# Start-up reordered: the first modulation's shift and scale pieces, the float32 copy of h moved to the Vector engine, and the order of the first up-projection tiles

A Trainium2 kernel in raw Bass, reviewed for correctness before it was run.

## The reference

~~~python
import jax, jax.numpy as jnp
from jax import lax
import numpy as np
D_MODEL = 1024
BATCH = 1
SEQ = 512
DEPTH = 1
CHUNK = 64
HEAD_DIM = 64
SB_HEADS = 8
FOX_HEADS = 8
SB_WIDTH = SB_HEADS * HEAD_DIM
FOX_WIDTH = FOX_HEADS * HEAD_DIM
MIX_WIDTH = SB_WIDTH + FOX_WIDTH
FFN_HIDDEN = 2816
Q_BLOCK = 128
N_SUBLAYERS = 3
EPS = 1e-6
IN_COLS = 3 * SB_WIDTH + 4 * FOX_WIDTH + FOX_HEADS
kernel_name = 'hybrid_stickbreak_forgetting_macaron_block'
def rmsnorm(x, g):
    xf = x.astype(jnp.float32)
    y = xf * lax.rsqrt(jnp.mean(xf * xf, axis=-1, keepdims=True) + EPS)
    return (y * g.astype(jnp.float32)).astype(x.dtype)
def modulate(x, g, shift, scale):
    return rmsnorm(x, g) * (1.0 + scale[:, None, :]) + shift[:, None, :]
def swiglu(h, w_up, w_down):
    gate, up = jnp.split(h @ w_up, 2, axis=-1)
    return (jax.nn.silu(gate) * up) @ w_down
def _to_blocks(a):
    b, s = a.shape[:2]
    return jnp.moveaxis(a.reshape(b, s // Q_BLOCK, Q_BLOCK, *a.shape[2:]), 1, 0)
def _from_blocks(o):
    o = jnp.moveaxis(o, 0, 1)
    b, nb, qb, h, dh = o.shape
    return o.reshape(b, nb * qb, h, dh)
def stick_breaking_attention(q, k, v):
    s_len = q.shape[1]
    scale = HEAD_DIM ** -0.5
    kf = k.astype(jnp.float32)
    vf = v.astype(jnp.float32)
    key_pos = jnp.arange(s_len)
    def block(args):
        q_blk, t0 = args
        z = jnp.einsum('bqhd,bkhd->bhqk', q_blk.astype(jnp.float32), kf) * scale
        q_pos = t0 + jnp.arange(Q_BLOCK)
        strict = key_pos[None, :] < q_pos[:, None]
        log_beta = jax.nn.log_sigmoid(z)
        log_keep = jnp.where(strict, log_beta - z, 0.0)
        suffix = lax.cumsum(log_keep, axis=3, reverse=True) - log_keep
        w = jnp.where(strict, jnp.exp(log_beta + suffix), 0.0)
        return jnp.einsum('bhqk,bkhd->bqhd', w, vf)
    t0s = jnp.arange(s_len // Q_BLOCK, dtype=jnp.int32) * Q_BLOCK
    o = lax.map(block, (_to_blocks(q), t0s))
    return _from_blocks(o).astype(v.dtype)
def forgetting_attention(q, k, v, log_f_cum):
    s_len = q.shape[1]
    scale = HEAD_DIM ** -0.5
    kf = k.astype(jnp.float32)
    vf = v.astype(jnp.float32)
    key_pos = jnp.arange(s_len)
    f_keys = jnp.moveaxis(log_f_cum, 1, 2)
    def block(args):
        q_blk, f_q, t0 = args
        z = jnp.einsum('bqhd,bkhd->bhqk', q_blk.astype(jnp.float32), kf) * scale
        z = z + jnp.moveaxis(f_q, 1, 2)[..., None] - f_keys[:, :, None, :]
        q_pos = t0 + jnp.arange(Q_BLOCK)
        causal = key_pos[None, :] <= q_pos[:, None]
        p = jax.nn.softmax(jnp.where(causal, z, -jnp.inf), axis=-1)
        return jnp.einsum('bhqk,bkhd->bqhd', p, vf)
    t0s = jnp.arange(s_len // Q_BLOCK, dtype=jnp.int32) * Q_BLOCK
    o = lax.map(block, (_to_blocks(q), _to_blocks(log_f_cum), t0s))
    return _from_blocks(o).astype(v.dtype)
def setup_inputs(seed: int = 0) -> dict:
    key = jax.random.key(seed)
    ks = jax.random.split(key, 24)
    f32 = jnp.float32
    def nrm(k, shape, s):
        return jax.random.normal(k, shape, f32) * s
    def gain(k, shape):
        return 1.0 + 0.05 * jax.random.normal(k, shape, f32)
    d = D_MODEL
    return {
        'x': jax.random.normal(ks[0], (BATCH, SEQ, d), f32),
        'c': jax.random.normal(ks[1], (BATCH, d), f32),
        'w_ada': nrm(ks[2], (DEPTH, d, 3 * N_SUBLAYERS * d), 0.5 * d ** -0.5),
        'b_ada': nrm(ks[3], (DEPTH, 3 * N_SUBLAYERS * d), 0.02),
        'g_ffn1': gain(ks[4], (DEPTH, d)),
        'w_ffn1_up': nrm(ks[5], (DEPTH, d, 2 * FFN_HIDDEN), d ** -0.5),
        'w_ffn1_down': nrm(ks[6], (DEPTH, FFN_HIDDEN, d), FFN_HIDDEN ** -0.5),
        'g_mix': gain(ks[7], (DEPTH, d)),
        'w_in': nrm(ks[8], (DEPTH, d, IN_COLS), d ** -0.5),
        'b_forget': 2.0 + 0.5 * jax.random.normal(ks[9], (DEPTH, FOX_HEADS), f32),
        'g_fox_q': gain(ks[10], (DEPTH, HEAD_DIM)),
        'g_fox_k': gain(ks[11], (DEPTH, HEAD_DIM)),
        'g_sb_out': gain(ks[12], (DEPTH, SB_WIDTH)),
        'g_fox_out': gain(ks[13], (DEPTH, FOX_WIDTH)),
        'w_out': nrm(ks[14], (DEPTH, MIX_WIDTH, d), MIX_WIDTH ** -0.5),
        'g_ffn2': gain(ks[15], (DEPTH, d)),
        'w_ffn2_up': nrm(ks[16], (DEPTH, d, 2 * FFN_HIDDEN), d ** -0.5),
        'w_ffn2_down': nrm(ks[17], (DEPTH, FFN_HIDDEN, d), FFN_HIDDEN ** -0.5),
        'g_final': gain(ks[18], (d,)),
    }
def reference(x, c, w_ada, b_ada, g_ffn1, w_ffn1_up, w_ffn1_down, g_mix, w_in, b_forget,
              g_fox_q, g_fox_k, g_sb_out, g_fox_out, w_out, g_ffn2, w_ffn2_up, w_ffn2_down,
              g_final):
    b, s, _ = x.shape
    cond = jax.nn.silu(c)
    split_pts = [3 * SB_WIDTH, 3 * SB_WIDTH + 3 * FOX_WIDTH, 3 * SB_WIDTH + 4 * FOX_WIDTH]
    for l in range(DEPTH):
        ada = (cond @ w_ada[l] + b_ada[l]).reshape(b, N_SUBLAYERS, 3, D_MODEL)
        shift, scale, gate = ada[:, :, 0], ada[:, :, 1], ada[:, :, 2]
        h = modulate(x, g_ffn1[l], shift[:, 0], scale[:, 0])
        x = x + 0.5 * gate[:, 0][:, None, :] * swiglu(h, w_ffn1_up[l], w_ffn1_down[l])
        h = modulate(x, g_mix[l], shift[:, 1], scale[:, 1])
        proj = h @ w_in[l]
        sb_qkv, fox_qkv, fox_gate, f_logit = jnp.split(proj, split_pts, axis=-1)
        sb_q, sb_k, sb_v = [t.reshape(b, s, SB_HEADS, HEAD_DIM) for t in jnp.split(sb_qkv, 3, axis=-1)]
        fx_q, fx_k, fx_v = [t.reshape(b, s, FOX_HEADS, HEAD_DIM) for t in jnp.split(fox_qkv, 3, axis=-1)]
        fx_q = rmsnorm(fx_q, g_fox_q[l])
        fx_k = rmsnorm(fx_k, g_fox_k[l])
        log_f = jax.nn.log_sigmoid(f_logit.astype(jnp.float32) + b_forget[l].astype(jnp.float32))
        log_f_cum = jnp.cumsum(log_f, axis=1)
        o_sb = stick_breaking_attention(sb_q, sb_k, sb_v)
        o_fx = forgetting_attention(fx_q, fx_k, fx_v, log_f_cum)
        o_sb = rmsnorm(o_sb, g_sb_out[l].reshape(SB_HEADS, HEAD_DIM)).reshape(b, s, SB_WIDTH)
        o_fx = rmsnorm(o_fx, g_fox_out[l].reshape(FOX_HEADS, HEAD_DIM)).reshape(b, s, FOX_WIDTH)
        o_fx = o_fx * jax.nn.sigmoid(fox_gate)
        mix = jnp.concatenate([o_sb, o_fx], axis=-1) @ w_out[l]
        x = x + gate[:, 1][:, None, :] * mix
        h = modulate(x, g_ffn2[l], shift[:, 2], scale[:, 2])
        x = x + 0.5 * gate[:, 2][:, None, :] * swiglu(h, w_ffn2_up[l], w_ffn2_down[l])
    return rmsnorm(x, g_final)
_drawn_inputs = setup_inputs
def setup_inputs(seed=0):
    import zlib
    import numpy as np
    out = dict(_drawn_inputs(seed))
    spreads = {}
    factors = {'g_ffn1': 7.599,
     'g_mix': 3.992,
     'g_fox_q': 8.0,
     'g_fox_k': 8.0,
     'g_sb_out': 27.889,
     'g_fox_out': 42.478,
     'g_ffn2': 7.903}
    for name, (base, spread) in spreads.items():
        noise = np.random.default_rng([zlib.crc32(name.encode()), seed]).standard_normal(out[name].shape)
        drawn = base * np.exp(spread * noise) if base else spread * noise
        out[name] = __import__('jax').numpy.asarray(drawn.astype(out[name].dtype))
    for name, factor in factors.items():
        out[name] = (out[name] * factor).astype(out[name].dtype)
    return out
~~~

## The kernel before

This version passed the check below.

Parts that the change does not touch are left out, as marked.

~~~python
from contextlib import ExitStack
import concourse.bass as bass
from concourse import mybir
ALU = mybir.AluOpType
ACT = mybir.ActivationFunctionType
F32 = mybir.dt.float32
F32R = mybir.dt.float32r
BF16 = mybir.dt.bfloat16
AX_X = mybir.AxisListType.X
EXP_LN_SET = "natural_log_exp_and_others"
P = 128
SEQ = 512
TB = SEQ // P
D = 1024
KC = D // P
FFN = 2816
FC = FFN // P
HD = 64
JOBS = 8
SBJ = 4
EPS = 1e-6
N_IDENT, N_CONSTS = 4, 15
NEG = -(2.0 ** 126)
WS = 1024
DOWN_PARTS = ((0, 8), (8, 8), (16, 6))
NAT_PARTS = ((0, 2), (2, 2), (4, 1), (5, 1)) + tuple((k, 2) for k in range(6, 22, 2))
NADA = 9 * KC
NBLOCK = 9
B_LOOP = 2
XR_BANK = (0, 1, 2, 3, 0, 1, 1, 3)
SCALE_A, SCALE_B, SHIFT_A, SHIFT_B = range(4)
UP_BLOCKS = (FC - 2) // 4
DOWN_CHUNKS = (3, 3, 2, 0)
T_UP1 = 0
T_DOWN1 = T_UP1 + 2 * FC
T_MIX = T_DOWN1 + 3 * KC
N_MIX = 4 * 2 + 2 * JOBS + (JOBS - SBJ)
T_OUT = T_MIX + N_MIX
T_UP2 = T_OUT + KC
T_DOWN2 = T_UP2 + 2 * FC
N_TILES = T_DOWN2 + 2 * len(NAT_PARTS)
RAW = 4
SPLIT = 2
UNITS = (
# ... lines 45 to 50 left out
PT_BLOCKS = 13
ZERO_BLOCK = 11
# ... lines 53 to 61 left out
CHUNKS = chunks()
PERIOD = ("StPaamUdamvbtDTxxLxE", "SmPdaabTvtUtEamxDL")
LAG_STAT, LAG_BANK, LAG_TILE = 4, 1, 5
BEHIND = 18
# ... lines 66 to 212 left out
STEPS, NORMS = mixer_steps()
# ... lines 214 to 216 left out
):
    ctx = ExitStack()
    with ctx:
        def sem(name):
            return ctx.enter_context(nc.semaphore(name))
        slab = ctx.enter_context(nc.sbuf_tensor("slab", [P, 207 * 256], F32))
# ... lines 223 to 297 left out
        gate_row = at("gate_row", [P, 1, D], F32, beyond + 3 * SEQ * 4)
        wf_hi = at("wf_hi", [P, KC * JOBS + P], F32R, beyond + 3 * SEQ * 4)
        wf_lo = at("wf_lo", [P, KC * JOBS + P], F32R, beyond + 3 * SEQ * 4 + 1024)
        wf_raw = at("wf_raw", [P, KC, JOBS], F32, beyond + 3 * SEQ * 4 + 2048)
        assert top[0] <= 207 * 1024
        assert region + 2 * FC * SEQ * 4 + 3 * D * 4 <= beyond + 3 * SEQ * 4
        bank = [ctx.enter_context(nc.psum_tensor(f"bank{i}", [P, SEQ], F32)) for i in range(8)]
        wf_zero = sem("wf_zero")
        piece_in = [[sem(f"piece{p}_in{n}") for n in range(KC // 2)] for p in range(4)]
        nat_sq, nat_ln, nat_rstd, xr_scaled = sem("nat_sq"), sem("nat_ln"), sem("nat_rstd"), sem("xr_scaled")
        xr_turned, xr_ready = sem("xr_turned"), sem("xr_ready")
        row_up, row_kept = sem("row_up"), sem("row_kept")
        first_full = sem("first_full")
        ada_red, amp_done = sem("ada_red"), sem("amp_done")
        rowsel_done, sq_zero = sem("rowsel_done"), sem("sq_zero")
        cond_e, cond_1, cond_r = sem("cond_e"), sem("cond_1"), sem("cond_r")
        vec_zero, vec_in, fbias_in, wf_in = sem("vec_zero"), sem("vec_in"), sem("fbias_in"), sem("wf_in")
        x_in = [sem(f"x_in{tb}") for tb in range(TB)]
        w_in_sem = [sem(f"w_loaded{i}") for i in range(RAW)]
        ada_in = [sem("ada_loaded0"), sem("ada_loaded1")]
        gfin_in = sem("gfin_in")
        consts = sem("consts")
        w_hi_done, w_lo_done, w_used = sem("w_hi_done"), sem("w_lo_done"), sem("w_used")
        vec_turned, vec_cols = sem("vec_turned"), sem("vec_cols")
        cond_ready = sem("cond_ready")
# ... lines 323 to 358 left out
        R_BADA, R_G = 0, (NADA, NADA + KC, NADA + 2 * KC)
        R_GO = NADA + 3 * KC
        R_C = R_GO + JOBS
        R_GQ, R_GK = R_C + KC, R_C + KC + 1
# ... lines 363 to 404 left out
        def _(pool):
# ... lines 406 to 427 left out
            assert made[0] == N_CONSTS
            pool.wait_ge(w_used, T_MIX)
            for n, part in enumerate((v_hi[:, :, :, 1, :], v_lo[:, :, :, 1, :], pt_hi[:, :, ZERO_BLOCK, :],
                                      pt_lo[:, :, ZERO_BLOCK, :], f_cum[:])):
# ... lines 432 to 434 left out
            for half in range(2):
                for n, (k0, nk) in enumerate(NAT_PARTS):
# ... lines 437 to 440 left out
                    g.tensor_tensor(tile, tile, gate_row[:, :, half * 512:(half + 1) * 512]
                                    .broadcast_to([P, nk, 512]), ALU.mult).then_inc(w_gated, 1)
                    pool.wait_ge(w_gated, len(NAT_PARTS) * half + n + 1)
        @block.sync
        def _(sp):
# ... lines 446 to 448 left out
            def load_up(ffn, base, f, j):
                for half in range(2):
                    load_w(base + 2 * f + half, 2 * j + half, tile8(w_raw, 2 * j + half),
                           up_v[ffn][:, :, bass.ds(f * P + half * FFN, P)])
            def load_up_first(n):
                c0 = n // 2 * P + n % 2 * FFN
                sp.dma_start(tile8(w_raw, n), up_v[0][:, :, c0:c0 + P]).then_inc(w_in_sem[n], 16)
            def load_ada(block, k):
                sp.wait_ge(ada_mul, KC * block + k - 1)
                sp.dma_start(ada_w[:, k % 2, :], ada_v[:, k, bass.ds(block * D, D)]).then_inc(ada_in[k % 2], 16)
            def load_piece(p):
                c0 = (p < 2) * D + p % 2 * SEQ
                for n in range(KC // 2):
                    sp.dma_start(ada_first[:, p, 2 * n:2 * n + 2, :], ada_v[:, 2 * n:2 * n + 2, c0:c0 + SEQ])\
                      .then_inc(piece_in[p][n], 16)
            for tb in range(TB):
                sp.dma_start(x_nat[:, tb, :], x[0, tb * P:(tb + 1) * P, :]).then_inc(x_in[tb], 16)
            load_piece(SCALE_A)
            load_piece(SCALE_B)
            load_up_first(0)
            load_piece(SHIFT_A)
            for n in range(1, 4):
                load_up_first(n)
            load_piece(SHIFT_B)
            sp.dma_start(b_f[:], b_forget.rearrange("o h -> h o")).then_inc(fbias_in, 16)
            sp.dma_start(wf_raw[:], in_v[:, :, 7 * 512:7 * 512 + JOBS]).then_inc(wf_in, 16)
            sp.wait_ge(ada_mul, 2 * KC)
            with sp.Fori(0, UP_BLOCKS) as i:
                for q in range(4):
                    load_up(0, T_UP1, 4 * i + 2 + q, q % 2)
                    if q % 2:
                        for k in range(2 * q - 2, 2 * q + 2):
                            load_ada(i + B_LOOP, k)
            with sp.Fori(0, 2) as i:
                for j in range(4):
                    for part, (k0, nk) in enumerate(DOWN_PARTS):
                        t = T_DOWN1 + 3 * j + part
# ... lines 486 to 504 left out
            with sp.Fori(0, 2) as i:
                for n, (k0, nk) in enumerate(NAT_PARTS):
                    load_w(len(NAT_PARTS) * i + T_DOWN2 + n, n % RAW, tile2(w_raw, n % RAW)[:, 0:nk, :],
                           down_v[1][:, k0:k0 + nk, bass.ds(i * 512, 512)])
                    if n == RAW - 1:
                        sp.wait_ge(w_used, T_DOWN2)
                        sp.dma_start(gfin_row[:, bass.ds(i * 512, 512)],
                                     g_final[bass.ds(i * 512, 512)].partition_broadcast(P)).then_inc(gfin_in, 16)
            for t in range(TB):
                sp.wait_ge(y_half, t + 1)
# ... lines 515 to 518 left out
        def _(pe):
# ... lines 520 to 526 left out
            def sum_squares(s):
# ... lines 528 to 531 left out
                mm(b[:], ones[:, 0:1].broadcast_to([P, P]), tmp_a[:, 1, :], start=False, stop=True)\
                    .then_inc(sum_done, 1)
            def scale_row(p, k):
                if k % 2 == 0:
                    pe.wait_ge(piece_in[p][k // 2], 16)
                last = mm(bank[4 + p][:], cond[:, k:k + 1].broadcast_to([P, P]), ada_first[:, p, k, :],
                          start=k == 0, stop=k == KC - 1)
                if k == KC - 1:
                    last.then_inc(row_up, 1)
            def scale_columns(p):
                pe.wait_ge(row_kept, p + 1)
                for j in range(4):
                    last = mm(bank[7 - 3 * p][:, j:j + 1], scale_line[0:1, p, j * P:(j + 1) * P], ones[0:1, :],
                              start=True, stop=True)
                last.then_inc(ada_col, 1)
            def shift_columns(p):
                pe.wait_ge(ada_mul, KC * (p - 1))
                for j in range(4):
# ... lines 550 to 552 left out
            def ada_turn(products, read):
                pe.wait_ge(ada_mul, products)
                pe.wait_ge(ada_out, read)
                for j in range(KC):
                    last = nc.tensor.transpose(bank[4 + j // 4][:, j % 4 * P:(j % 4 + 1) * P],
                                               ada_acc[:, j * P:(j + 1) * P], ident[:])
                last.then_inc(ada_col, 1)
            def warm(n):
                for _ in range(n):
                    mm(bank[6][:].rearrange("p (b n) -> p b n", n=P), ident_bf[:],
                       ident_bf[:].rearrange("p (o n) -> p o n", o=1).broadcast_to([P, 4, P]), start=True, stop=True)
            def turn_x(k):
# ... lines 565 to 573 left out
                last.then_inc(x_turned, 1)
            def turn_xr(k):
                if k < 4:
                    pe.wait_ge(x_upd, k + 5)
                else:
                    pe.wait_ge(xr_ready, k - 3 if k < 6 else k)
                for tb in range(TB):
                    if k == 0:
# ... lines 582 to 589 left out
            pe.wait_ge(vec_in, 16 * 11)
            nc.tensor.transpose(bank[7][:, 0:P], vecs[:], ident[:]).then_inc(vec_turned, 1)
            turn_x(4)
            turn_x(5)
            pe.wait_ge(cond_ready, 1)
            for k in range(KC):
                scale_row(SCALE_A, k)
                if k < 2:
                    turn_x(k + 6)
                else:
                    turn_xr(k - 2)
            pe.wait_ge(consts, N_CONSTS)
            for k in range(4):
                scale_row(SCALE_B, k)
                if k == 1:
                    scale_columns(SCALE_A)
            for k in range(6, KC):
                turn_xr(k)
            warm(4)
            shift_columns(SHIFT_A)
            scale_row(SCALE_B, 4)
            def tile_chunk(base, n, k, hi2, lo2):
                hi, lo = (w_hi, w_lo) if n < SPLIT else (hi2, lo2)
                if k == 0:
                    split_ready(base + n)
                return three(bank[2 * (n % 2) + n // 2][:], tile8(hi, n % 2)[:, k, :], tile8(lo, n % 2)[:, k, :],
                             h_hi[:, k, :], h_lo[:, k, :], k == 0, k == KC - 1)
            def first_tiles(base, k, hi2, lo2):
                for n in range(4):
                    last = tile_chunk(base, n, k, hi2, lo2)
                    if k == KC - 1:
                        last.then_inc(w_used, 1)
            def first_pair(f, k):
                pe.wait_ge(h_done, k + 1)
                for n in (2 * f, 2 * f + 1):
                    last = tile_chunk(T_UP1, n, k, w2_hi, w2_lo)
                    if k == KC - 1:
                        last.then_inc(w_used, 1)
            pe.wait_ge(xr_ready, KC)
            for k in range(4):
                first_pair(0, k)
            for k in range(5, KC):
                scale_row(SCALE_B, k)
            for k in range(4):
                first_pair(1, k)
                if k == 0:
                    scale_columns(SCALE_B)
            shift_columns(SHIFT_B)
            for f in range(2):
                for k in range(4, KC):
                    first_pair(f, k)
            def up_pair(base, f, j, hid0):
                for half in range(2):
                    split_ready(base + 2 * f + half)
                    if half == 0:
                        pe.wait_ge(hid_f32, hid0 + f - 1)
                    for k in range(KC):
                        last = three(bank[2 * half + j][:], tile8(w_hi, half)[:, k, :], tile8(w_lo, half)[:, k, :],
                                     h_hi[:, k, :], h_lo[:, k, :], k == 0, k == KC - 1)
                    last.then_inc(w_used, 1)
            with pe.Fori(0, UP_BLOCKS) as i:
                for q in range(4):
                    up_pair(T_UP1, 4 * i + 2 + q, q % 2, 0)
                ada_turn(KC * i + 3 * KC, i + 4)
            pe.wait_ge(hid_done, FC - 1)
            with pe.Fori(0, 2) as i:
                for j in range(4):
                    n = 4 * i + j
                    pe.wait_ge(x_upd, n + KC - 1)
                    for part, (k0, nk) in enumerate(DOWN_PARTS):
# ... lines 660 to 663 left out
                        for k in range(nk):
                            last = three(bank[j % 2][:], tile8(w_hi, t % 2)[:, k, :], tile8(w_lo, t % 2)[:, k, :],
                                         hid_hi[:, k0 + k, :], hid_lo[:, k0 + k, :],
                                         part == 0 and k == 0, k0 + k == FC - 1)
                        last.then_inc(w_used, 1)
                        if j == 3 and part == 0:
                            ada_turn(KC * i + (UP_BLOCKS + 3) * KC, i + 4 + UP_BLOCKS)
            sum_squares(1)
            pe.wait_ge(wf_split, 1)
            pe.wait_ge(ada_out, NBLOCK + 2)
            for k in range(KC):
                pe.wait_ge(h_done, KC + k + 1)
                last = three(bank[5][:], wf_hi[:, k * JOBS:k * JOBS + P], wf_lo[:, k * JOBS:k * JOBS + P],
                             h_hi[:, k, :], h_lo[:, k, :],
# ... lines 678 to 681 left out
            for step in STEPS:
                kind = step[0]
                if kind == "proj":
# ... lines 685 to 707 left out
                    if half == 1:
                        last.then_inc(w_used, 1)
                elif kind == "out":
                    _, n, k0, k1 = step
# ... lines 712 to 824 left out
            for tb in (0, 2, 1, 3):
                pe.wait_ge(hid_f32, 2 * FC - 1 + tb % 2)
                start_with_x(tb, 0)
            for half in range(2):
                for n, (k0, nk) in enumerate(NAT_PARTS):
# ... lines 830 to 842 left out
                    if n < len(NAT_PARTS) - 1:
                        last.then_inc(w_used, 1)
        @block.scalar
        def _(act):
            a = nc.scalar.activation
            def split_hi(t, slot=None, raw=None, used=None):
# ... lines 849 to 854 left out
                if used is not None:
                    act.wait_ge(w_used, used + 1)
                elif isinstance(t, int):
                    act.wait_ge(*tile_used(t - SPLIT))
                else:
                    act.wait_ge(w_used, t - SPLIT + 1)
                a(w_hi[:, s, :], w_raw[:, r, :], ACT.Copy).then_inc(w_hi_done, 1)
            nc.scalar.preload_act_table_set(EXP_LN_SET)
            act.wait_ge(vec_zero, 1)
# ... lines 864 to 873 left out
            def keep_x(k):
                act.wait_ge(x_turned, k + 1)
                a(xT[:, k, :], bank[k % 4][:], ACT.Copy).then_inc(x_upd, 1)
            for tb in range(TB):
                if tb >= 2:
                    act.wait_ge(nat_sq, tb - 1)
                square_nat(tb)
            act.wait_ge(nat_sq, TB)
            a(small[:, 20:24], small[:, 16:20], ACT.Ln, bias=EPS, scale=1.0 / D).then_inc(nat_ln, 1)
            act.wait_ge(nat_ln, 1)
            a(small[:, 20:24], small[:, 20:24], ACT.Exp, scale=-0.5).then_inc(nat_rstd, 1)
            keep_x(0)
            act.wait_ge(vec_turned, 1)
            a(vcol[:], bank[7][:, 0:P], ACT.Copy).then_inc(vec_cols, 1)
            act.wait_ge(vec_cols, 1)
            a(cond[:], col(R_C, KC), ACT.Exp, scale=-1.0).then_inc(cond_e, 1)
            for k in range(1, KC):
                keep_x(k)
            def make_rstd(s):
                act.wait_ge(sum_done, s)
                a(rstd[:], bank[3 if s == 2 else 6][:], ACT.Ln, bias=EPS, scale=1.0 / D).then_inc(ln_done, 1)
                act.wait_ge(ln_done, s)
                a(rstd[:], rstd[:], ACT.Exp, scale=-0.5).then_inc(rstd_done, 1)
            def make_h_chunk(s, k):
                n = KC * s + k
                act.wait_ge(xn_done, n)
                a(h_hi[:, k, :], tmp[:, k % 4, :], ACT.Identity,
                  bias=ada[:, 3 * KC * s + k:3 * KC * s + k + 1]).then_inc(h_hi_done, 1)
            def make_h(s):
                for k in range(KC):
                    make_h_chunk(s, k)
                    if s == 2 and k == 0:
                        split_first(T_UP2 + 3, w3_hi)
            def split_first(t, hi):
                act.wait_ge(w_in_sem[t % RAW], landed(t, t % RAW))
                a(hi[:, t % SPLIT, :], w_raw[:, t % RAW, :], ACT.Copy).then_inc(w_hi_done, 1)
            def keep_xr(k):
                act.wait_ge(xr_turned, k + 1)
                if k == 0:
                    act.wait_ge(x_turned, KC)
                a(xr[:, k, :], bank[XR_BANK[k]][:], ACT.Copy).then_inc(xr_ready, 1)
            def split_up(n):
                act.wait_ge(w_in_sem[n], 16)
                if n == 2:
                    act.wait_ge(xr_turned, KC)
                a((w_hi if n < 2 else w2_hi)[:, n % SPLIT, :], w_raw[:, n, :], ACT.Copy).then_inc(w_hi_done, 1)
            def keep_line(p):
                act.wait_ge(row_up, p + 1)
                a(scale_line[0:1, p, :], bank[4 + p][0:1, :], ACT.Copy).then_inc(row_kept, 1)
            def h_first(k):
                act.wait_ge(ada_out, 2 if k < 4 else 4)
                act.wait_ge(amp_done, 1 if k < 4 else 2)
                a(h_hi[:, k, :], xr[:, k, :], ACT.Identity, bias=ada[:, k:k + 1], scale=amp[:, k:k + 1])\
                    .then_inc(h_hi_done, 1)
                if k >= 4:
                    act.wait_ge(h_done, k - 3)
                if k:
                    a(tmp[:, k % 4, :], xr[:, k, :], ACT.Identity, bias=ada[:, k:k + 1], scale=amp[:, k:k + 1])\
                        .then_inc(xn_done, 1)
            def silu_first(f):
                act.wait_ge(w_used, 2 * f + 1)
                act.wait_ge(h_done, KC)
                a(tmp_a[:, f, :], bank[f][:], ACT.Silu).then_inc(silu_done, 1)
            for k in range(6):
                keep_xr(k)
            keep_line(SCALE_A)
            split_up(0)
            for k in range(6, KC):
                keep_xr(k)
            h_first(0)
            split_up(1)
            h_first(1)
            h_first(2)
            split_up(2)
            h_first(3)
            split_up(3)
            keep_line(SCALE_B)
            def up_chunk(base, f, j, hid0):
                for half in range(2):
                    t = base + 2 * f + half
                    split_hi(t + SPLIT, half, (2 * j + half + SPLIT) % RAW)
                    if half == 0:
                        a(tmp_a[:, j, :], bank[j][:], ACT.Silu).then_inc(silu_done, 1)
                hidden_high(f, j, hid0)
            def hidden_high(f, j, hid0):
                act.wait_ge(hid_f32, hid0 + f + 1)
                a(hid_hi[:, bass.ds(f, 1), :], tmp_b[:, j:j + 1, :], ACT.Copy).then_inc(hid_hi_done, 1)
            nc.scalar.preload_act_table_set("silu_and_others")
            for k in range(4, KC):
                h_first(k)
            split_hi(2 * SPLIT, used=0)
            split_hi(2 * SPLIT + 1, used=1)
            silu_first(0)
            act.wait_ge(w_used, 4)
            hidden_high(0, 0, 0)
            silu_first(1)
            hidden_high(1, 1, 0)
            with act.Fori(1, FC // 2) as i:
                for j in range(2):
                    up_chunk(T_UP1, 2 * i + j, j, 0)
            nc.scalar.preload_act_table_set(EXP_LN_SET)
            with act.Fori(0, 2) as i:
                for j in range(4):
# ... lines 977 to 981 left out
                    act.wait_ge(sq_added, n + 1)
                    a(tmp_a[:, j % 2:j % 2 + 1, :], xT[:, bass.ds(n, 1), :], ACT.Square).then_inc(sq_done, 1)
            make_rstd(1)
            make_h(1)
# ... lines 986 to 989 left out
            for step in STEPS:
# ... lines 991 to 996 left out
                elif kind == "forget":
                    if step[1] == 0:
                        act.wait_ge(f_logit, 1)
                        act.wait_ge(fbias_in, 16)
                        a(f_z, bank[5][0:JOBS, :], ACT.Identity, bias=b_f[:]).then_inc(f_act, 1)
                    elif step[1] == 1:
                        act.wait_ge(f_act, 1)
                        a(f_e, f_z, ACT.Abs).then_inc(f_act, 1)
                        act.wait_ge(f_act, 2)
                        a(f_e, f_e, ACT.Exp, scale=-1.0).then_inc(f_act, 1)
                    elif step[1] == 2:
                        act.wait_ge(f_act, 3)
                        a(f_e, f_e, ACT.Ln, bias=1.0).then_inc(f_act, 1)
                    elif step[1] == 4:
                        act.wait_ge(f_dve, 3)
                        act.wait_ge(mix_zero, 5)
                        a(f_cum[0:JOBS, :], f_e, ACT.Copy).then_inc(f_act, 1)
                elif kind == "evac":
                    ci = step[1]
                    what, n, b, tile = CHUNKS[ci]
                    act.wait_ge(w_used, tile + (2 if what == "v" else 1))
                    if what == "v":
                        if n >= 2:
# ... lines 1020 to 1025 left out
                    elif what == "g":
                        act.wait_ge(g_copy, gates + 1)
                        a(sig[:, n % 2, :], sig[:, n % 2, :], ACT.Exp, scale=-1.0).then_inc(g_exp, 1)
                        act.wait_ge(g_exp, gates + 1)
                        a(sig[:, n % 2, :], sig[:, n % 2, :], ACT.Ln, bias=1.0).then_inc(g_ln, 1)
                        act.wait_ge(g_ln, gates + 1)
                        a(sig[:, n % 2, :], sig[:, n % 2, :], ACT.Exp, scale=-1.0).then_inc(g_ready, 1)
                        gates += 1
                    else:
                        if n >= 2:
                            act.wait_ge(s_done, 5 * (n - 1))
                        a(qk_hi[:, n % 2, int(what == "k"), :], bank[b][:], ACT.Copy,
                          scale=0.125 if what == "q" else 1.0).then_inc(chunk_hi, 1)
                        n_hi += 1
                elif kind == "square":
# ... lines 1041 to 1127 left out
            for h in range(2):
                act.wait_ge(row_done, h + 1)
                a(gate_row[:, 0, h * 512:(h + 1) * 512], bank[6 + h][:], ACT.Copy).then_inc(row_copied, 1)
            make_h(2)
            nc.scalar.preload_act_table_set("silu_and_others")
            split_hi(T_UP2 + 2 * SPLIT, used=T_UP2)
            for j in range(2):
                act.wait_ge(w_used, T_UP2 + 2 * j + 1)
                a(tmp_a[:, j, :], bank[j][:], ACT.Silu).then_inc(silu_done, 1)
            split_hi(T_UP2 + 2 * SPLIT + 1, used=T_UP2 + 1)
# ... lines 1138 to 1144 left out
            def square_out(half, tb):
                n = TB * half + tb
                act.wait_ge(out_acc, n + 1)
                if n >= 2:
                    act.wait_ge(ssq_done, n - 1)
                a(tmp_b[:, tb % 2, :], bank[n][:], ACT.Square, accum_out=small[:, 16 + n:17 + n]).then_inc(ssq_done, 1)
            for t in range(T_DOWN2 + SPLIT, T_DOWN2 + len(NAT_PARTS) + SPLIT):
                split_hi(t)
# ... lines 1153 to 1157 left out
            for tb in range(TB):
# ... lines 1159 to 1161 left out
                a(small[:, 28 + tb:29 + tb], small[:, 20 + tb:21 + tb], ACT.Ln, bias=small[:, 24 + tb:25 + tb],
                  scale=1.0 / D).then_inc(fln_done, 1)
                act.wait_ge(fln_done, tb + 1)
                a(small[:, 28 + tb:29 + tb], small[:, 28 + tb:29 + tb], ACT.Exp, scale=-0.5).then_inc(frstd_done, 1)
        @block.vector
        def _(dve):
# ... lines 1168 to 1177 left out
            def ada_product(k, source, products):
# ... lines 1179 to 1183 left out
                ins.then_inc(ada_mul, 1)
            def piece_product(p, k):
                c0 = p % 2 * SEQ
                if k % 2 == 0:
                    dve.wait_ge(piece_in[p][k // 2], 16)
                if k == 0:
                    ins = v.tensor_scalar(ada_acc[:, c0:c0 + SEQ], ada_first[:, p, 0, :], cond[:, 0:1], None, ALU.mult)
                else:
                    dve.wait_ge(ada_mul, KC * (p - 2) + k)
                    ins = v.scalar_tensor_tensor(ada_acc[:, c0:c0 + SEQ], ada_first[:, p, k, :], cond[:, k:k + 1],
                                                 ada_acc[:, c0:c0 + SEQ], ALU.mult, ALU.add)
                ins.then_inc(ada_mul, 1)
            def piece_sum(order, c0, b):
                dve.wait_ge(ada_col, order)
                v.tensor_tensor(ada[:, c0:c0 + 4], bank[b][:, 0:4], vcol[:, c0:c0 + 4], ALU.add).then_inc(ada_out, 1)
            def first_amp(half):
                dve.wait_ge(ada_out, 2 * half + 1)
                v.scalar_tensor_tensor(amp[:, 4 * half:4 * half + 4], ada[:, KC + 4 * half:KC + 4 * half + 4], 1.0,
                                       vcol[:, R_G[0] + 4 * half:R_G[0] + 4 * half + 4], ALU.add, ALU.mult)\
                    .then_inc(amp_done, 1)
            def block_product(block, k):
                dve.wait_ge(ada_in[k % 2], 64 * block + 16 * (k // 2) - 112)
                ada_product(k, ada_w[:, k % 2, :], KC * block + k)
            def ada_sum(block, columns):
                dve.wait_ge(ada_col, columns)
                for half in range(2):
                    v.tensor_reduce(small[:, 16 + 4 * half:20 + 4 * half],
                                           bank[4 + half][:].rearrange("p (j n) -> p j n", n=P), AX_X, ALU.add).then_inc(ada_red, 1)
                dve.wait_ge(ada_red, 2 * columns - 8)
                v.tensor_tensor(ada[:, bass.ds(KC * block, KC)], small[:, 16:24], vcol[:, bass.ds(KC * block, KC)], ALU.add)\
                    .then_inc(ada_out, 1)
            def coefficients(s):
                dve.wait_ge(ada_out, 3 * s + 4)
                v.scalar_tensor_tensor(amp[:], ada[:, (3 * s + 1) * KC:(3 * s + 2) * KC], 1.0, col(R_G[s], KC),
                                       ALU.add, ALU.mult).then_inc(coef, 1)
                dve.wait_ge(coef, s)
            def x_normed(s, k):
                n = KC * s + k
                if k >= 4:
                    dve.wait_ge(h_done, n - 3)
                v.scalar_tensor_tensor(tmp[:, k % 4, :], xT[:, k, :], amp[:, k:k + 1], rstd[:], ALU.mult, ALU.mult)\
                    .then_inc(xn_done, 1)
            def h_low(n):
                s, k = divmod(n, KC)
                dve.wait_ge(h_hi_done, n + 1)
                v.scalar_tensor_tensor(h_lo[:, k, :], tmp[:, k % 4, :], ada[:, 3 * KC * s + k:3 * KC * s + k + 1],
                                       h_hi[:, k, :].bitcast(F32), ALU.add, ALU.subtract).then_inc(h_done, 1)
            def split_first_lo(t, hi, lo):
                dve.wait_ge(w_hi_done, t + 1)
# ... lines 1233 to 1235 left out
            def normed(s):
                dve.wait_ge(rstd_done, s)
                for k in range(KC):
                    x_normed(s, k)
                    if k:
                        h_low(KC * s + k - 1)
                    if s == 2 and k == 1:
                        split_first_lo(T_UP2 + 3, w3_hi, w3_lo)
                h_low(KC * s + KC - 1)
            def split_up(n):
                dve.wait_ge(w_hi_done, n + 1)
                hi, lo = (w_hi, w_lo) if n < 2 else (w2_hi, w2_lo)
                v.tensor_tensor(lo[:, n % SPLIT, :], w_raw[:, n, :], hi[:, n % SPLIT, :].bitcast(F32), ALU.subtract)\
                    .then_inc(w_lo_done, 1)
            def h_low_first(k):
                dve.wait_ge(h_hi_done, k + 1)
                if k:
                    dve.wait_ge(xn_done, k)
                else:
                    dve.wait_ge(first_full, 1)
                v.tensor_tensor(h_lo[:, k, :], tmp[:, k % 4, :], h_hi[:, k, :].bitcast(F32), ALU.subtract)\
                    .then_inc(h_done, 1)
            def hidden_first(f):
                dve.wait_ge(silu_done, f + 1)
                dve.wait_ge(w_used, 2 * f + 2)
                v.tensor_tensor(tmp_b[:, f, :], tmp_a[:, f, :], bank[2 + f][:], ALU.mult).then_inc(hid_f32, 1)
            def hidden_low(f, j, hid0):
                dve.wait_ge(hid_hi_done, hid0 + f + 1)
                v.tensor_tensor(hid_lo[:, bass.ds(f, 1), :], tmp_b[:, j:j + 1, :],
                                hid_hi[:, bass.ds(f, 1), :].bitcast(F32), ALU.subtract).then_inc(hid_done, 1)
            dve.wait_ge(cond_e, 1)
            v.tensor_scalar(cond[:], cond[:], 1.0, None, ALU.add).then_inc(cond_1, 1)
            dve.wait_ge(cond_1, 1)
            v.reciprocal(cond[:], cond[:]).then_inc(cond_r, 1)
            dve.wait_ge(cond_r, 1)
            dve.wait_ge(vec_cols, 1)
            v.tensor_tensor(cond[:], cond[:], col(R_C, KC), ALU.mult).then_inc(cond_ready, 1)
            dve.wait_ge(nat_rstd, 1)
            for tb in range(TB):
                v.tensor_scalar(xr_nat[:, tb, :], x_nat[:, tb, :], small[:, 20 + tb:21 + tb], None, ALU.mult)\
                    .then_inc(xr_scaled, 1)
            dve.wait_ge(consts, N_CONSTS)
            v.tensor_copy(rowsel[:], rowsel_f[:]).then_inc(rowsel_done, 1)
            dve.wait_ge(cond_ready, 1)
            for k in range(KC):
                piece_product(SHIFT_A, k)
            piece_sum(1, KC, 7)
            first_amp(0)
            split_up(0)
            piece_sum(2, 0, 6)
            dve.wait_ge(amp_done, 1)
            dve.wait_ge(ada_out, 2)
            dve.wait_ge(xr_ready, 1)
            v.tensor_scalar(tmp[:, 0, :], xr[:, 0, :], amp[:, 0:1], ada[:, 0:1], ALU.mult, ALU.add).then_inc(first_full, 1)
            h_low_first(0)
            split_up(1)
            h_low_first(1)
            h_low_first(2)
            split_up(2)
            for k in range(3):
                piece_product(SHIFT_B, k)
            h_low_first(3)
            split_up(3)
            piece_sum(3, KC + 4, 4)
            first_amp(1)
            for k in range(3, KC):
                piece_product(SHIFT_B, k)
            piece_sum(4, 4, 5)
            for k in range(4, KC):
                h_low_first(k)
            split_lo(2 * SPLIT)
            split_lo(2 * SPLIT + 1)
            hidden_first(0)
            hidden_low(0, 0, 0)
            hidden_first(1)
            hidden_low(1, 1, 0)
            def hidden(base, f, j, hid0, first=False):
                dve.wait_ge(silu_done, hid0 + f + 1)
                dve.wait_ge(w_used, base + 2 * f + 2)
                if not first:
                    dve.wait_ge(hid_done, hid0 + f - 1)
                v.tensor_tensor(tmp_b[:, j, :], tmp_a[:, j, :], bank[2 + j][:], ALU.mult).then_inc(hid_f32, 1)
            with dve.Fori(0, UP_BLOCKS) as i:
                for q in range(4):
# ... lines 1320 to 1326 left out
            def start_squares(s):
                dve.wait_ge(hid_f32, FC)
                if s == 2:
                    dve.wait_ge(scan_done, 5 * SBJ)
                v.memset(tmp_a[:, 1, :], 0.0).then_inc(sq_zero, 1)
                v.memset(ssum[:], 0.0).then_inc(sq_added, 1)
            def add_squares(s, n, j):
                dve.wait_ge(sq_zero, s)
                dve.wait_ge(sq_done, n + KC * (s - 1))
                dve.wait_ge(sq_added, n + 1 + (KC + 1) * (s - 1))
                v.tensor_tensor(ssum[:], ssum[:], tmp_a[:, (j + 1) % 2, :], ALU.add).then_inc(sq_added, 1)
            dve.wait_ge(wf_in, 16)
            dve.wait_ge(wf_zero, 2)
# ... lines 1340 to 1344 left out
            g0 = 2 * KC
            dve.wait_ge(ada_out, 5)
            v.tensor_scalar(gate[:], ada[:, g0:g0 + KC], 0.5, None, ALU.mult).then_inc(gacc_done, 1)
            start_squares(1)
            dve.wait_ge(gacc_done, 1)
            with dve.Fori(0, 2) as i:
                for j in range(4):
                    n = 4 * i + j
                    for part in range(3):
# ... lines 1354 to 1360 left out
                        split_lo(12 * i + t + SPLIT, (t + SPLIT) % SPLIT, (t + SPLIT) % RAW)
                    dve.wait_ge(w_used, 12 * i + T_DOWN1 + 3 * j + 3)
                    v.scalar_tensor_tensor(xT[:, bass.ds(n, 1), :], bank[j % 2][:].rearrange("p (o s) -> p o s", o=1),
                                           gate[:, bass.ds(n, 1)], xT[:, bass.ds(n, 1), :], ALU.mult, ALU.add)\
# ... lines 1365 to 1369 left out
            for step in STEPS:
# ... lines 1371 to 1373 left out
                elif kind == "more":
                    split_first_lo(T_OUT + step[1], w3_hi, w3_lo)
                    if step[1] == 2:
                        v.tensor_copy(gate[:], ada[:, 5 * KC:6 * KC]).then_inc(gacc_done, 1)
                        dve.wait_ge(gacc_done, 2)
                        dve.wait_ge(max_done, 5 * (JOBS - SBJ))
# ... lines 1380 to 1552 left out
_INS = ["x", "c", "w_ada", "b_ada", "g_ffn1", "w_ffn1_up", "w_ffn1_down", "g_mix", "w_in", "b_forget", "g_fox_q",
        "g_fox_k", "g_sb_out", "g_fox_out", "w_out", "g_ffn2", "w_ffn2_up", "w_ffn2_down", "g_final"]
_OUTS = [((1, SEQ, D), "float32")]
def kernel(**inputs):
# ... lines 1557 to 1562 left out
    for name in _INS:
        a = _np.ascontiguousarray(inputs[name])
        arrays[f"in_{name}_dram"] = a
        args.append(nc.dram_tensor(f"in_{name}_dram", a.shape, _mybir.dt.from_np(a.dtype), kind="ExternalInput").ap())
    for i, (shape, dtype) in enumerate(_OUTS):
        dt = _mybir.dt.from_np(_np.dtype(dtype))
        args.append(nc.dram_tensor(f"out_{i}_dram", shape, dt, kind="ExternalOutput").ap())
# ... lines 1570 to 1573 left out
~~~

## The change

The change shortens the path from the first loads to the first up-projection matmuls. The SHIFT_A piece is loaded first, so its Vector-engine products and column sums finish while the SCALE rows are still being accumulated. The full-precision modulated chunk moves from the Scalar engine to the Vector engine as `h_full`, counted on `xn_done`, and `first_full` goes away. The Tensor engine now finishes both scale rows early and starts on tiles 0 to 2 over the first half of h before the second half's shift is ready.

~~~diff
--- before.py
+++ after.py
@@ -306,9 +306,8 @@
         piece_in = [[sem(f"piece{p}_in{n}") for n in range(KC // 2)] for p in range(4)]
         nat_sq, nat_ln, nat_rstd, xr_scaled = sem("nat_sq"), sem("nat_ln"), sem("nat_rstd"), sem("xr_scaled")
         xr_turned, xr_ready = sem("xr_turned"), sem("xr_ready")
         row_up, row_kept = sem("row_up"), sem("row_kept")
-        first_full = sem("first_full")
         ada_red, amp_done = sem("ada_red"), sem("amp_done")
         rowsel_done, sq_zero = sem("rowsel_done"), sem("sq_zero")
         cond_e, cond_1, cond_r = sem("cond_e"), sem("cond_1"), sem("cond_r")
         vec_zero, vec_in, fbias_in, wf_in = sem("vec_zero"), sem("vec_in"), sem("fbias_in"), sem("wf_in")
@@ -462,15 +461,15 @@
                     sp.dma_start(ada_first[:, p, 2 * n:2 * n + 2, :], ada_v[:, 2 * n:2 * n + 2, c0:c0 + SEQ])\
                       .then_inc(piece_in[p][n], 16)
             for tb in range(TB):
                 sp.dma_start(x_nat[:, tb, :], x[0, tb * P:(tb + 1) * P, :]).then_inc(x_in[tb], 16)
+            load_piece(SHIFT_A)
             load_piece(SCALE_A)
             load_piece(SCALE_B)
-            load_up_first(0)
-            load_piece(SHIFT_A)
-            for n in range(1, 4):
+            for n in range(3):
                 load_up_first(n)
             load_piece(SHIFT_B)
+            load_up_first(3)
             sp.dma_start(b_f[:], b_forget.rearrange("o h -> h o")).then_inc(fbias_in, 16)
             sp.dma_start(wf_raw[:], in_v[:, :, 7 * 512:7 * 512 + JOBS]).then_inc(wf_in, 16)
             sp.wait_ge(ada_mul, 2 * KC)
             with sp.Fori(0, UP_BLOCKS) as i:
@@ -598,17 +597,17 @@
                     turn_x(k + 6)
                 else:
                     turn_xr(k - 2)
             pe.wait_ge(consts, N_CONSTS)
-            for k in range(4):
+            shift_columns(SHIFT_A)
+            scale_row(SCALE_B, 0)
+            scale_columns(SCALE_A)
+            for k in range(1, KC):
                 scale_row(SCALE_B, k)
-                if k == 1:
-                    scale_columns(SCALE_A)
-            for k in range(6, KC):
-                turn_xr(k)
-            warm(4)
-            shift_columns(SHIFT_A)
-            scale_row(SCALE_B, 4)
+                if k < 3:
+                    turn_xr(5 + k)
+            warm(2)
+            scale_columns(SCALE_B)
             def tile_chunk(base, n, k, hi2, lo2):
                 hi, lo = (w_hi, w_lo) if n < SPLIT else (hi2, lo2)
                 if k == 0:
                     split_ready(base + n)
@@ -626,19 +625,24 @@
                     if k == KC - 1:
                         last.then_inc(w_used, 1)
             pe.wait_ge(xr_ready, KC)
             for k in range(4):
-                first_pair(0, k)
-            for k in range(5, KC):
-                scale_row(SCALE_B, k)
+                pe.wait_ge(h_done, k + 1)
+                for n in range(2):
+                    tile_chunk(T_UP1, n, k, w2_hi, w2_lo)
             for k in range(4):
-                first_pair(1, k)
-                if k == 0:
-                    scale_columns(SCALE_B)
+                tile_chunk(T_UP1, 2, k, w2_hi, w2_lo)
             shift_columns(SHIFT_B)
-            for f in range(2):
-                for k in range(4, KC):
-                    first_pair(f, k)
+            for k in range(4, KC):
+                pe.wait_ge(h_done, k + 1)
+                for n in range(2):
+                    last = tile_chunk(T_UP1, n, k, w2_hi, w2_lo)
+                    if k == KC - 1:
+                        last.then_inc(w_used, 1)
+            for n in range(2, 4):
+                for k in range(4 if n == 2 else 0, KC):
+                    last = tile_chunk(T_UP1, n, k, w2_hi, w2_lo)
+                last.then_inc(w_used, 1)
             def up_pair(base, f, j, hid0):
                 for half in range(2):
                     split_ready(base + 2 * f + half)
                     if half == 0:
@@ -895,9 +899,9 @@
                 act.wait_ge(ln_done, s)
                 a(rstd[:], rstd[:], ACT.Exp, scale=-0.5).then_inc(rstd_done, 1)
             def make_h_chunk(s, k):
                 n = KC * s + k
-                act.wait_ge(xn_done, n)
+                act.wait_ge(xn_done, n + 1)
                 a(h_hi[:, k, :], tmp[:, k % 4, :], ACT.Identity,
                   bias=ada[:, 3 * KC * s + k:3 * KC * s + k + 1]).then_inc(h_hi_done, 1)
             def make_h(s):
                 for k in range(KC):
@@ -924,44 +928,41 @@
                 act.wait_ge(ada_out, 2 if k < 4 else 4)
                 act.wait_ge(amp_done, 1 if k < 4 else 2)
                 a(h_hi[:, k, :], xr[:, k, :], ACT.Identity, bias=ada[:, k:k + 1], scale=amp[:, k:k + 1])\
                     .then_inc(h_hi_done, 1)
-                if k >= 4:
-                    act.wait_ge(h_done, k - 3)
-                if k:
-                    a(tmp[:, k % 4, :], xr[:, k, :], ACT.Identity, bias=ada[:, k:k + 1], scale=amp[:, k:k + 1])\
-                        .then_inc(xn_done, 1)
             def silu_first(f):
                 act.wait_ge(w_used, 2 * f + 1)
                 act.wait_ge(h_done, KC)
                 a(tmp_a[:, f, :], bank[f][:], ACT.Silu).then_inc(silu_done, 1)
             for k in range(6):
                 keep_xr(k)
             keep_line(SCALE_A)
-            split_up(0)
             for k in range(6, KC):
                 keep_xr(k)
             h_first(0)
+            h_first(1)
+            split_up(0)
+            h_first(2)
             split_up(1)
-            h_first(1)
-            h_first(2)
+            h_first(3)
+            keep_line(SCALE_B)
             split_up(2)
-            h_first(3)
-            split_up(3)
-            keep_line(SCALE_B)
+            def hidden_high(f, j, hid0):
+                act.wait_ge(hid_f32, hid0 + f + 1)
+                a(hid_hi[:, bass.ds(f, 1), :], tmp_b[:, j:j + 1, :], ACT.Copy).then_inc(hid_hi_done, 1)
             def up_chunk(base, f, j, hid0):
                 for half in range(2):
                     t = base + 2 * f + half
                     split_hi(t + SPLIT, half, (2 * j + half + SPLIT) % RAW)
                     if half == 0:
                         a(tmp_a[:, j, :], bank[j][:], ACT.Silu).then_inc(silu_done, 1)
                 hidden_high(f, j, hid0)
-            def hidden_high(f, j, hid0):
-                act.wait_ge(hid_f32, hid0 + f + 1)
-                a(hid_hi[:, bass.ds(f, 1), :], tmp_b[:, j:j + 1, :], ACT.Copy).then_inc(hid_hi_done, 1)
             nc.scalar.preload_act_table_set("silu_and_others")
-            for k in range(4, KC):
-                h_first(k)
+            h_first(4)
+            h_first(5)
+            split_up(3)
+            h_first(6)
+            h_first(7)
             split_hi(2 * SPLIT, used=0)
             split_hi(2 * SPLIT + 1, used=1)
             silu_first(0)
             act.wait_ge(w_used, 4)
@@ -1196,9 +1197,9 @@
             def piece_sum(order, c0, b):
                 dve.wait_ge(ada_col, order)
                 v.tensor_tensor(ada[:, c0:c0 + 4], bank[b][:, 0:4], vcol[:, c0:c0 + 4], ALU.add).then_inc(ada_out, 1)
             def first_amp(half):
-                dve.wait_ge(ada_out, 2 * half + 1)
+                dve.wait_ge(ada_out, half + 2)
                 v.scalar_tensor_tensor(amp[:, 4 * half:4 * half + 4], ada[:, KC + 4 * half:KC + 4 * half + 4], 1.0,
                                        vcol[:, R_G[0] + 4 * half:R_G[0] + 4 * half + 4], ALU.add, ALU.mult)\
                     .then_inc(amp_done, 1)
             def block_product(block, k):
@@ -1246,14 +1247,17 @@
                 dve.wait_ge(w_hi_done, n + 1)
                 hi, lo = (w_hi, w_lo) if n < 2 else (w2_hi, w2_lo)
                 v.tensor_tensor(lo[:, n % SPLIT, :], w_raw[:, n, :], hi[:, n % SPLIT, :].bitcast(F32), ALU.subtract)\
                     .then_inc(w_lo_done, 1)
+            def h_full(k):
+                dve.wait_ge(xr_ready, k + 1)
+                if k >= 4:
+                    dve.wait_ge(h_done, k - 3)
+                v.tensor_scalar(tmp[:, k % 4, :], xr[:, k, :], amp[:, k:k + 1], ada[:, k:k + 1], ALU.mult, ALU.add)\
+                    .then_inc(xn_done, 1)
             def h_low_first(k):
                 dve.wait_ge(h_hi_done, k + 1)
-                if k:
-                    dve.wait_ge(xn_done, k)
-                else:
-                    dve.wait_ge(first_full, 1)
+                dve.wait_ge(xn_done, k + 1)
                 v.tensor_tensor(h_lo[:, k, :], tmp[:, k % 4, :], h_hi[:, k, :].bitcast(F32), ALU.subtract)\
                     .then_inc(h_done, 1)
             def hidden_first(f):
                 dve.wait_ge(silu_done, f + 1)
@@ -1278,32 +1282,42 @@
             v.tensor_copy(rowsel[:], rowsel_f[:]).then_inc(rowsel_done, 1)
             dve.wait_ge(cond_ready, 1)
             for k in range(KC):
                 piece_product(SHIFT_A, k)
-            piece_sum(1, KC, 7)
+            piece_sum(1, 0, 6)
+            piece_sum(2, KC, 7)
             first_amp(0)
-            split_up(0)
-            piece_sum(2, 0, 6)
             dve.wait_ge(amp_done, 1)
             dve.wait_ge(ada_out, 2)
-            dve.wait_ge(xr_ready, 1)
-            v.tensor_scalar(tmp[:, 0, :], xr[:, 0, :], amp[:, 0:1], ada[:, 0:1], ALU.mult, ALU.add).then_inc(first_full, 1)
+            h_full(0)
+            h_full(1)
             h_low_first(0)
+            h_low_first(1)
+            h_full(2)
+            split_up(0)
+            h_low_first(2)
             split_up(1)
-            h_low_first(1)
-            h_low_first(2)
-            split_up(2)
-            for k in range(3):
-                piece_product(SHIFT_B, k)
+            h_full(3)
             h_low_first(3)
-            split_up(3)
             piece_sum(3, KC + 4, 4)
             first_amp(1)
-            for k in range(3, KC):
+            for k in range(4):
+                piece_product(SHIFT_B, k)
+            split_up(2)
+            for k in range(4, KC):
                 piece_product(SHIFT_B, k)
             piece_sum(4, 4, 5)
-            for k in range(4, KC):
-                h_low_first(k)
+            dve.wait_ge(amp_done, 2)
+            dve.wait_ge(ada_out, 4)
+            h_full(4)
+            h_full(5)
+            h_low_first(4)
+            h_low_first(5)
+            h_full(6)
+            h_low_first(6)
+            split_up(3)
+            h_full(7)
+            h_low_first(7)
             split_lo(2 * SPLIT)
             split_lo(2 * SPLIT + 1)
             hidden_first(0)
             hidden_low(0, 0, 0)
~~~

## The check

The check is the build for the chip, then a run in the instruction-level simulator with its race detector on. The run must end, and the outputs must be finite and agree with the reference within bounds. The ways it can end:

A. it passes
B. a data race: two accesses to the same memory (SBUF, PSUM or DRAM) that nothing orders, a PSUM bank conflict among them
C. a semaphore race: a wait that different increments can meet, or an increment or clear that is not ordered with a wait and can change what the wait sees
D. deadlock or hang: instructions wait on each other for ever, whether the build finds the cycle, the simulator stops, or the run times out
E. NaN or inf turns up in an output or on the way
F. wrong values: finite, but they differ from the reference by more than the check allows
G. a read of memory that was never written or still holds another tile's data, or an access out of bounds
H. the build refuses the kernel: no space, an operand or instruction that the hardware rules do not allow, or a check of the builder such as low-precision accumulation
I. the chip stops the program with an error

## The review, before the run

**Semaphore counts.**
- `xn_done` used to receive 7 increments at start-up. `h_full` now gives 8, so `make_h_chunk` waiting for `n + 1` is right: at s=1, k=0 it needs 9 = 8 + 1.
- `h_low_first(k)` waits for `xn_done` k+1 and `h_hi_done` k+1, which is right.
- `ada_col` order on PE is now SHIFT_A, SCALE_A, SCALE_B, SHIFT_B. DVE matches it with `piece_sum(1, 0, 6)`, `piece_sum(2, KC, 7)`, `piece_sum(3, KC + 4, 4)` and `piece_sum(4, 4, 5)`.
- `first_amp` needs `ada_out` 2 and 3, which is `half + 2`.
- `w_used` still rises in tile order 0, 1, 2, 3. Those tiles use banks 0, 2, 1, 3, so `silu_first` and `hidden_first` remain correct.

**Deadlock.** No cycle was found.
- ACT reaches `keep_line(SCALE_B)` before anything that needs `ada_col` 3.
- PE needs `w_lo_done` 3 for tile 2 before `shift_columns(SHIFT_B)`. DVE does `split_up(2)` before the last four SHIFT_B products, and ACT's `split_up(2)` precedes `h_first(4)`.
- `turn_xr` still covers 0 to 7: 0–5 in the first loop, then 6 and 7 through `turn_xr(5 + k)`.

**SBUF.**
- In `h_full`, `tmp[:, k % 4, :]` is reused only after `h_done` k-3, which is `h_low_first(k - 4)`.
- `xr` is covered on DVE by `xr_ready` k+1.
- On ACT, `h_first(0..3)` waits for `ada_out` 2. That follows `row_kept` 1, which ACT raises after `keep_xr(5)`.
- `h_first(4..7)` waits for `ada_out` 4, which follows PE's `xr_ready` KC.
- `ada_acc` halves are rewritten only after the matching `ada_col` wait.
- SP's `ada_mul` 2*KC still implies that every `scale_row` has finished, because the SHIFT_B products follow `piece_sum(3, ...)`.

**PSUM banks.**
- Bank 4 (SCALE_A row, then SCALE_B columns) is ordered by `row_kept`.
- Bank 5 (SCALE_B row, then SHIFT_B columns) is ordered by `row_kept` 2.
- Bank 7 (vector transpose, then SCALE_A columns) is ordered through ACT.
- Banks 0–3 pass from `xr` to the tiles behind `pe.wait_ge(xr_ready, KC)`.

**Bank 6 is the least trustworthy place.** `warm` writes the whole of `bank[6]`. Before the change, `warm(4)` ran ahead of `shift_columns(SHIFT_A)`, so both were PE writes in program order and DVE read the bank afterwards.

Now `shift_columns(SHIFT_A)` puts the shift columns in bank 6 first. DVE reads `bank[6][:, 0:4]` in `piece_sum(1, 0, 6)`, and PE later issues `warm(2)` into the same bank. That needs a PE wait on `ada_out` ≥ 1 between the two. The waits PE passes on the way are:
- `scale_row(SCALE_B, k)`: `piece_in[1][...]`, from a DMA that SP issues with no wait.
- `scale_columns(SCALE_A)`: `row_kept` 1, raised by ACT after `row_up` 1.
- `turn_xr(6)` and `turn_xr(7)`: `xr_ready` 6 and 7, raised by ACT's `keep_xr(5)` and `keep_xr(6)`.

ACT's first wait on `ada_out` is in `h_first(0)`, after `keep_xr(7)`. None of these three sources therefore depends on DVE's read. PE's `xr_ready` KC and `row_kept` 2 waits come after `warm(2)`.

In practice DVE is probably already parked on `ada_col` and reads early, so the values would likely survive. Still, no chain of semaphores orders the read before the write. A PE write against a Vector read of one bank and quadrant is also the collision that the Trainium skill's PSUM page says the hardware does not arbitrate. A race detector that works from ordering should report it.

**Numerics.** `h_full` computes `xr * amp + ada` on DVE while `h_hi` comes from ACT. Chunk 0 already did this, and the low part takes up the difference.

Chances: A 10%, B 81%, C 2%, D 2%, E 1%, F 2%, G 1%, H 1%, I 0%.
Forecast: B

## The result

The version failed with a data race.

~~~text
PsumBankConflict: PSUM bank conflict (core 0): PE WRITE(bank6) and the earlier DVE READ(bank6) both use PSUM bank 6, partitions 0-31, and nothing orders them: the earlier instruction is DVE instruction #20 and engine PE is only synchronized with DVE instructions through #19. Two engines may not access one 2048-byte PSUM bank within the same 32-partition quadrant at the same time, reads included and whether or not their bytes overlap (here partitions 0-127 on DVE and 0-127 on PE): the bank is one single-ported RAM per partition and the hardware does not arbitrate. On trn2 the NEFF runs to completion and NRT reports TRAINIUM_NC_ERROR_TYPE_PSUM_COLLISION (NRT_EXEC_COMPLETED_WITH_ERR, code 1004), a colliding read can return corrupted data and a colliding Activation or DVE write is mostly dropped; measured for every pairing of a PE write, an Activation read or write and a DVE read or write in one block, clean across quadrants and across banks. Order the two with a semaphore wait, or put them on different banks. (neuron-cc's scheduler fences such pairs, in a pass concourse does not run; Tile serializes the accesses to each PSUM bank.)
Prior Instruction I-6080 : DVE TensorTensor wait:S[ada_col]>=1 out=[dt.float32@ada_62_set:[[72, 128], [1, 4]]] in=[dt.float32@bank6_set:[[512, 128], [1, 4]], dt.float32@vcol_61_set:[[128, 128], [1, 4]]] op=AluOpType.add  update:S[ada_out]++1
Current Instruction I-1019 :  PE Matmult out=[dt.float32@bank6_set:[[512, 128], [1, 512]]] in=[dt.bfloat16@ident_bf_54_set:[[128, 128], [0, 4], [1, 128]], dt.bfloat16@ident_bf_54_set:[[128, 128], [1, 128]]] start_tensor_calc=True stop_tensor_calc=True tile_size=(128, 128) tile_position=(0, 0) 
~~~

## The repair

A later version passed the same check. Against the failing version:

~~~diff
--- before.py
+++ after.py
@@ -599,35 +599,30 @@
                     turn_xr(k - 2)
             pe.wait_ge(consts, N_CONSTS)
             shift_columns(SHIFT_A)
             scale_row(SCALE_B, 0)
             scale_columns(SCALE_A)
             for k in range(1, KC):
                 scale_row(SCALE_B, k)
                 if k < 3:
                     turn_xr(5 + k)
-            warm(2)
+            pe.wait_ge(ada_out, 1)
+            warm(4)
             scale_columns(SCALE_B)
             def tile_chunk(base, n, k, hi2, lo2):
                 hi, lo = (w_hi, w_lo) if n < SPLIT else (hi2, lo2)
                 if k == 0:
                     split_ready(base + n)
                 return three(bank[2 * (n % 2) + n // 2][:], tile8(hi, n % 2)[:, k, :], tile8(lo, n % 2)[:, k, :],
                              h_hi[:, k, :], h_lo[:, k, :], k == 0, k == KC - 1)
             def first_tiles(base, k, hi2, lo2):
                 for n in range(4):
                     last = tile_chunk(base, n, k, hi2, lo2)
-                    if k == KC - 1:
-                        last.then_inc(w_used, 1)
-            def first_pair(f, k):
-                pe.wait_ge(h_done, k + 1)
-                for n in (2 * f, 2 * f + 1):
-                    last = tile_chunk(T_UP1, n, k, w2_hi, w2_lo)
                     if k == KC - 1:
                         last.then_inc(w_used, 1)
             pe.wait_ge(xr_ready, KC)
             for k in range(4):
                 pe.wait_ge(h_done, k + 1)
                 for n in range(2):
                     tile_chunk(T_UP1, n, k, w2_hi, w2_lo)
             for k in range(4):
                 tile_chunk(T_UP1, 2, k, w2_hi, w2_lo)
~~~

## Which parts matter

Each of these was run through the same check:

- only the part of the repair at lines 608 to 608 (from `warm(2)`) of the failing version: passed the check
- only the part of the repair at lines 619 to 624 (from `if k == KC - 1:`) of the failing version: failed with a data race, as before

## Why

**The fault.** In the failing version PE issues, in this order:

1. `shift_columns(SHIFT_A)`, whose result DVE takes from bank 6
2. `scale_row(SCALE_B, 0)` and `scale_columns(SCALE_A)`
3. `scale_row(SCALE_B, k)` for k = 1 to 7, with `turn_xr(5 + k)` for k = 1 and 2
4. `warm(2)`, whose matmuls write all of `bank[6]`

DVE reads the shift columns in `piece_sum(1, 0, 6)`, which waits for `ada_col` 1 and raises `ada_out` to 1. The edge from PE's columns to DVE's read is there. The edge back, from DVE's read to PE's next write of bank 6, is missing.

**The message.** The prior instruction is a DVE TensorTensor add with `wait:S[ada_col]>=1`, reading four columns of bank 6 and raising `ada_out`. That is `piece_sum(1, 0, 6)`. The current instruction is a PE Matmult on `ident_bf` with a broadcast of four, writing 512 columns of bank 6. That is `warm`.

The numbers fit as well. `shift_columns` waits for `ada_mul` at `KC * (p - 1)`, which is 8 for SHIFT_A, so PE knows that the eighth `piece_product(SHIFT_A, k)` has finished. In DVE's code the next instruction is `piece_sum(1, 0, 6)`. This agrees with PE being synchronized through #19 while the read is #20.

No later wait on the way to `warm(2)` adds to that. `piece_in` comes from DMAs. `row_kept` 1 and `xr_ready` 6 and 7 come from ACT, which reaches its first wait on `ada_out` only in `h_first(0)`, after all eight `keep_xr` calls.

The old order was safe. `warm(4)` stood before `shift_columns(SHIFT_A)`, so both were PE writes in program order and DVE read afterwards. Moving the shift columns ahead of the warm-up put the warm-up after a reader on another engine.

**The repair.** `pe.wait_ge(ada_out, 1)` removes the fault. The first increment of `ada_out` is attached to the reading instruction itself, so PE cannot start `warm` until the read has completed. This is a real ordering and does not merely silence the check. It adds no cycle: after the SHIFT_A products, for which PE has already waited, DVE's read waits only for `ada_col` 1, which PE raises in `shift_columns(SHIFT_A)` earlier in its own code.

The run of the part at line 608 alone passed. That part holds both the wait and the change from `warm(2)` to `warm(4)`. The count cannot supply order, since it only adds writes to the same bank. The wait with `warm(2)` kept was not run, and neither was `warm(4)` without the wait.

The removal of `first_pair` has nothing to do with the fault. The change had already taken out all of its calls, and that part alone failed with the same race.

**Not settled.** No run shows whether the read and the warm-up overlap in time. Putting `warm` back before `shift_columns(SHIFT_A)` should also restore the order (not run).

## On a chip

It can do harm. The Trainium skill's PSUM page says that a PE write and a Vector read of one bank and quadrant at the same time are not arbitrated: the run ends with status 1004 and the read can return wrong data. By the code, a read that came after the warm-up would take warm-up products in place of the shift sums; whether the two meet in time on a chip is not shown.

## The review in hindsight

The forecast was right, and it named both instructions and the missing edge. The deciding step was to notice that `warm` writes the whole of bank 6 and now follows `shift_columns(SHIFT_A)`. The review then listed the waits PE passes between `shift_columns(SHIFT_A)` and `warm(2)` and traced each to its source: `piece_in` to DMA, and `row_kept` 1 and `xr_ready` 6 and 7 to ACT ahead of its first `ada_out` wait. The edge it asked for, "a PE wait on `ada_out` ≥ 1 between the two", is the line the repair adds.

One link was left out, without harm to the result. PE does wait on DVE inside `shift_columns`, for `ada_mul` 8. That wait covers DVE only up to the last SHIFT_A product, one instruction short of the read. Naming it would have shown exactly how far PE's knowledge of DVE goes, as the message later did with #19 and #20.

## What to carry to other kernels

When writes to a PSUM bank are moved within one engine's stream, look for a reader on another engine that now falls between two of them. Check the edge from that reader back to the next writer as carefully as the edge that feeds it. Trace every wait passed in between to its source, because a wait on the reader's engine may cover only instructions before the read. Filler work such as warm-up matmuls counts as a write to its bank.
